# A change to a kernel

A Trainium2 kernel in Tile for eight cores. Each change is traced through the code before it is run; then its result is given, and at the end why.

## The inputs

From the reference program:

~~~python
D_MODEL = 1024
BATCH = 1
SEQ = 128
DEPTH = 1
DEC_BATCH = 1
DEC_SEQ = 512
PAST_LEN = 128
GRID_W = 64
D_HYENA = 1024
N_HEADS = 16
HEAD_DIM = 64
D_ATTN = N_HEADS * HEAD_DIM
WIN_ROWS_MAX = 8
WIN_COLS = 16
FILTER_EMB = 33
FILTER_BANDS = (FILTER_EMB - 1) // 2
FILTER_HIDDEN = 64
DECAY_TARGET = 1e-2
FAST_DECAY_PCT = 0.3
SLOW_DECAY_PCT = 1.5
MIN_DECAY = math.log(DECAY_TARGET) / SLOW_DECAY_PCT
MAX_DECAY = math.log(DECAY_TARGET) / FAST_DECAY_PCT
DECAY_SHIFT = 0.05
LN_EPS = 1e-5
ALPHA = (2.0 * DEPTH) ** 0.25
BETA = (8.0 * DEPTH) ** -0.25
D_IN = 4 * D_HYENA + 4 * D_ATTN + 2 * D_MODEL
NEG_INF = -1e30
kernel_name = "hyena_natten_gated_deepnorm_step"
~~~

The reference program's inputs, by name, type and shape, before any split over the cores:

~~~text
x_prompt: bfloat16 [1, 128, 1024]
x_sample: bfloat16 [1, 512, 1024]
c: bfloat16 [1, 1024]
cache_k: bfloat16 [1, 1, 128, 16, 64]
cache_v: bfloat16 [1, 1, 128, 16, 64]
c_ctx: bfloat16 [1024]
w_ada: bfloat16 [1, 1024, 3072]
b_ada: bfloat16 [1, 3072]
w_in: bfloat16 [1, 1024, 10240]
conv_w: bfloat16 [1, 3, 3072]
conv_b: bfloat16 [1, 3072]
filt_w1: bfloat16 [1, 33, 64]
filt_b1: bfloat16 [1, 64]
filt_w2: bfloat16 [1, 64, 64]
filt_b2: bfloat16 [1, 64]
filt_w3: bfloat16 [1, 64, 2048]
filt_freq: bfloat16 [1, 2, 64]
hyena_d: bfloat16 [1, 1024]
rpb: bfloat16 [1, 16, 15, 31]
w_bh: bfloat16 [1, 1024, 1024]
w_ba: bfloat16 [1, 1024, 1024]
w_out: bfloat16 [1, 1024, 1024]
ln_g: bfloat16 [1, 1024]
ln_b: bfloat16 [1, 1024]
~~~

## The kernel

This version passes the check below.

~~~python
import math
import ml_dtypes
import numpy as np
import concourse.bass as bass
from concourse import mybir
from concourse.replica_groups import get_cc_xor_peer_info
BF = mybir.dt.bfloat16
F32 = mybir.dt.float32
ACT = mybir.ActivationFunctionType
ALU = mybir.AluOpType
AX = mybir.AxisListType
MESH = ("core_a", "core_b", "hbm")
GROUPS = [list(range(8))]
NEG = -1e30
ALPHA = 2.0 ** 0.25
LN_EPS = 1e-5
BANDS = 16
def input_shard_spec():
    return {
        "cache_k": (None, None, None, MESH, None),
        "cache_v": (None, None, None, MESH, None),
        "rpb": (None, MESH, None, None),
        "hyena_d": (None, MESH),
        "c": (None, MESH),
        "c_ctx": (MESH,),
        "w_ada": (None, MESH, None),
    }
def bf(a):
    return np.ascontiguousarray(np.asarray(a, np.float64).astype(np.float32).astype(ml_dtypes.bfloat16))
def zfeat(L):
    t = np.linspace(0.0, 1.0, L).astype(np.float32).astype(np.float64)[:, None]
    bands = np.linspace(1e-4, BANDS - 1, BANDS).astype(np.float32).astype(np.float64)[None]
    w = 2.0 * math.pi * np.arange(L, dtype=np.float64)[:, None] / L
    return np.concatenate([t, np.cos(bands * w), -np.sin(bands * w)], axis=-1)
def make_consts():
    zs, zp = zfeat(512), zfeat(128)
    z = np.concatenate([zs[0::2], zs[1::2], zp], 0).T
    hi = bf(z).astype(np.float64)
    zc = bf(np.concatenate([hi, z - hi], 0).reshape(66, 8, 80).transpose(1, 0, 2).reshape(528, 80))
    deltas = np.abs(np.linspace(math.log(1e-2) / 1.5, math.log(1e-2) / 0.3, 1024))
    ts, tp = np.linspace(0, 1, 512), np.linspace(0, 1, 128)
    dec = np.concatenate(
        [
            (np.exp(-np.concatenate([ts[0::2], ts[1::2]])[:, None] * deltas) + 0.05) * 2.0 ** -9,
            (np.exp(-tp[:, None] * deltas) + 0.05) * 2.0 ** -7,
        ],
        0,
    )
    dec = bf(dec.reshape(5, 128, 8, 128).transpose(2, 1, 0, 3).reshape(8 * 128, 640))
    f = np.arange(256)
    t = np.arange(256)
    th = math.pi / 1024
    te = np.outer(2 * t, 2 * f + 1) * th
    to = np.outer(2 * t + 1, 2 * f + 1) * th
    tile2 = lambda m: m.reshape(2, 128, 256).transpose(1, 0, 2).reshape(128, 512)
    fw = [tile2(m) for m in (np.cos(te), np.sin(te), np.cos(to), np.sin(to))]
    iv = [tile2(m) for m in (np.cos(te).T, np.sin(te).T)]
    a = np.outer(np.arange(128), 2 * np.arange(128) + 1) * (math.pi / 256)
    xp = [np.cos(a), np.sin(a), np.cos(a).T, np.sin(a).T]
    dft = bf(np.concatenate(fw + iv + xp, 1))
    q2 = np.arange(128) % 16
    qc = (15 - q2)[:, None]
    kc24, kc32 = np.arange(24)[None], np.arange(32)[None]
    inw = lambda kc, c0: np.where((kc >= c0) & (kc < c0 + 16), 0.0, NEG)
    m0 = inw(kc24, np.clip(qc - 8, 0, 48))
    m1 = inw(kc32, qc)
    m3 = inw(kc24 + 40, np.clip(48 + qc - 8, 0, 48))
    al = bf(ALPHA).astype(np.float64)
    ey = np.eye(128)[:, 0:80]
    misc = bf(np.concatenate([np.eye(128), np.eye(128)[::-1], m0, m1, m3, al * ey, (ALPHA - al) * ey], 1))
    return zc, dec, dft, misc
def kernel(tc, ins, outs):
    nc = tc.nc
    zc_np, dec_np, dft_np, misc_np = make_consts()
    zc_d = nc.inline_tensor(zc_np, name="zc_const")
    dec_d = nc.inline_tensor(dec_np, name="dec_const")
    dft_d = nc.inline_tensor(dft_np, name="dft_const")
    misc_d = nc.inline_tensor(misc_np, name="misc_const")
    pad_d = nc.inline_tensor(np.zeros((1, 128), ml_dtypes.bfloat16), name="pad_const")
    w_in = ins["w_in"][0].rearrange("(k p) c -> p k c", p=128)
    x_p, x_s = ins["x_prompt"][0], ins["x_sample"][0]
    PE, AC, DV = mybir.EngineType.PE, mybir.EngineType.Activation, mybir.EngineType.DVE
    sync, vec, act, pool = nc.sync, nc.vector, nc.scalar, nc.gpsimd
    from contextlib import ExitStack
    with ExitStack() as es:
        sb = es.enter_context(tc.sbuf_pool(name="sb", bufs=1))
        wk = es.enter_context(tc.sbuf_pool(name="wk", bufs=3))
        dr = es.enter_context(tc.tile_pool(name="dr", bufs=1, space=bass.MemoryType.DRAM))
        pp = es.enter_context(tc.psum_pool(name="pp", bufs=1))
        NB = dict(mm=2, S=2, T=1, O=1, d=2)
        def bank(tag, dt=F32):
            return pp.tile([128, 512 if dt == F32 else 1024], dt, tag=tag, bufs=NB[tag], name="ps_" + tag)
        def mm(out, lhsT, rhs, start, stop):
            nc.tensor.matmul(out, lhsT, rhs, start=start, stop=stop)
        def tt(eng, out, a, b, op):
            eng.tensor_tensor(out=out, in0=a, in1=b, op=op)
        def ts(eng, out, a, s1, s2, op0, op1):
            eng.tensor_scalar(out=out, in0=a, scalar1=s1, scalar2=s2, op0=op0, op1=op1)
        def stt(out, a, s, b, op0, op1):
            vec.scalar_tensor_tensor(out=out, in0=a, scalar=s, in1=b, op0=op0, op1=op1)
        def ftile(name):
            return wk.tile([128, 640], F32, tag="f", bufs=5, name=name)
        cond = sb.tile([128, 2], BF, name="cond")
        early = sb.tile([128, 8192], BF, name="early", tag="early")
        xin = early[:, 0:5120].rearrange("p (n c) -> p n c", n=5)
        wada = early[:, 5120:7168].rearrange("p (j c) -> p j c", j=16)
        wadg = early[:, 7168:8192].rearrange("p (j c) -> p j c", j=8)
        misc = sb.tile([128, 496], BF, name="misc")
        ident, antid = misc[:, 0:128], misc[:, 128:256]
        masks = misc[:, 256:336]
        dalpha = misc[0:80, 336:496].rearrange("p (i t) -> p i t", i=2)
        rowb = sb.tile([24, 128], BF, name="rowb")
        rowf = sb.tile([8, 128], BF, name="rowf")
        rowc = sb.tile([16, 128], BF, name="rowc")
        zc = sb.tile([66, 80], BF, name="zc")
        w1d = sb.tile([66, 128], BF, name="w1d")
        w2d = sb.tile([128, 64], BF, name="w2d")
        warmz = sb.tile([128, 512], BF, name="warmz")
        modl = sb.tile([128, 32], F32, name="modl")
        modlg = sb.tile([128, 16], F32, name="modlg")
        vec.memset(warmz[:], 0.0)
        vec.memset(rowf[:], 0.0)
        vec.memset(rowc[:], 0.0)
        wa = ins["w_ada"][0].rearrange("p (j c) -> p j c", c=128)
        xsr = x_s.rearrange("(n p) d -> p n d", p=128)
        warm = sb.tile([80, 1], F32, name="warm")
        act.activation(warm[:], warmz[0:80, 0:1], ACT.Silu)
        act.dma_start(out=cond[:, 0:1], in_=ins["c"][0].rearrange("(p o) -> p o", o=1))
        sync.dma_start(out=wada, in_=wa[:, 0:16])
        sync.dma_start(out=cond[:, 1:2], in_=ins["c_ctx"][:].rearrange("(p o) -> p o", o=1))
        act.dma_start(out=misc[:], in_=misc_d[:, :])
        act.dma_start(out=rowb[:], in_=ins["b_ada"][0].rearrange("(j c) -> j c", c=128))
        ppid = pool.partition_id()
        pool.dma_start(out=zc[:], in_=zc_d[bass.ds(ppid * 66, 66), :])
        w1s, w2s = ins["filt_w1"][0], ins["filt_w2"][0]
        pool.dma_start(out=w1d[:, 0:64], in_=bass.AP(w1s.tensor, w1s.offset, [[0, 2], [64, 33], [1, 64]]))
        pool.dma_start(out=rowf[0:1, 0:64], in_=ins["filt_b1"][:, :])
        pool.dma_start(out=rowf[1:2, 0:64], in_=ins["filt_b2"][:, :])
        pool.dma_start(out=rowf[2:4, 0:64], in_=ins["filt_freq"][0])
        pool.dma_start(out=w2d[:], in_=bass.AP(w2s.tensor, w2s.offset, [[0, 2], [64, 64], [1, 64]]))
        for n in range(4):
            sync.dma_start(out=xin[:, n], in_=xsr[:, n])
        pid = sync.partition_id()
        pcol = pid * 128
        win = sb.tile([128, 10, 8, 128], BF, name="win")
        SEC = dict(v=0, x1=1, x0=2, gh=3, q=4, k=5, vv=6, ga=7, mh=8, ma=9)
        def load_w(*names):
            for n in names:
                s = SEC[n]
                sync.dma_start(out=win[:, s], in_=w_in[:, :, bass.ds(pcol + s * 1024, 128)])
        csil = sb.tile([128, 2], BF, name="csil")
        def mod_partial(out, w, n):
            ps = bank("d")
            for j in range(n):
                mm(ps[:, 2 * j : 2 * j + 2], w[:, j, :], csil[:], True, True)
            vec.tensor_copy(out=out[:], in_=ps[:, 0 : 2 * n])
        def gather(dst, src, kind="repeat", stream=None):
            pat = "R p f -> S p R f" if kind == "repeat" else "R P S F -> S P R F"
            with tc.collective(replica_groups=GROUPS, shared_outs=[dst], sems=1, stream=stream) as cc:
                (recv,) = cc.sems
                inc = cc.remote_dma_broadcast_einops(dst, src, remote_sem=recv, **{kind: pat})
                cc.wait_inc(recv, inc, acquire=[dst])
        es.enter_context(tc.manual_schedule(engines={PE, AC, DV}))
        for i in range(7):
            mm(bank("mm")[:, :], warmz[:, 0:128], warmz[:], True, True)
        act.activation(csil[:], cond[:], ACT.Silu)
        mod_partial(modl, wada, 16)
        modp = sb.tile([128, 8, 32], F32, name="modp")
        modpg = sb.tile([128, 8, 16], F32, name="modpg")
        gather(modp[:], modl[:])
        mark = dr.tile([1, 2], F32, name="mark")
        sync.dma_start(out=mark[:], in_=modl[0:1, 0:2])
        for i in range(2):
            kk = slice(4 * i, 4 * i + 4)
            sync.dma_start(out=win[:, 0, kk], in_=w_in[:, kk, bass.ds(pcol, 128)])
        sync.dma_start(out=xin[:, 4], in_=x_p)
        load_w("x1")
        sync.dma_start(
            out=rowc[0:9, :], in_=ins["conv_w"][0].rearrange("k (s c) -> (k s) c", s=3)[:, bass.ds(pcol, 128)]
        )
        sync.dma_start(
            out=rowc[9:12, :], in_=ins["conv_b"][0].rearrange("(s c) -> s c", s=3)[:, bass.ds(pcol, 128)]
        )
        sync.dma_start(out=rowc[12:13, :], in_=ins["hyena_d"][:, :])
        rp = dr.tile([1, 1184], BF, name="rp")
        sync.dma_start(out=rp[:, 0:64], in_=pad_d[:, 0:64])
        sync.dma_start(out=rp[:, 64 : 64 + 930], in_=ins["rpb"][:, :, :, :].rearrange("o h a b -> o (h a b)"))
        sync.dma_start(out=rp[:, 994:1122], in_=pad_d[:, :])
        load_w("q", "k")
        sync.dma_start(out=wadg, in_=wa[:, 16:24])
        load_w("vv", "ga")
        brow = sb.tile([128, 2, 256], BF, name="brow")
        rpa = rp[:]
        for r in range(8):
            src = bass.AP(rpa.tensor, rpa.offset + 64 - 8 + r * 31, [[1, 16], [465, 2], [1, 256]])
            sync.dma_start(out=brow[16 * r : 16 * r + 16, :, :], in_=src)
        ck = sb.tile([128, 128], BF, name="ck")
        cv = sb.tile([128, 128], BF, name="cv")
        sync.dma_start(out=ck[:], in_=ins["cache_k"][0, 0].rearrange("t h d -> t (h d)"))
        sync.dma_start(out=cv[:], in_=ins["cache_v"][0, 0].rearrange("t h d -> t (h d)"))
        load_w("x0")
        w3 = sb.tile([64, 2, 128], BF, name="w3")
        sync.dma_start(
            out=w3[:], in_=ins["filt_w3"][0].rearrange("h (s c) -> h s c", s=2)[:, :, bass.ds(pcol, 128)]
        )
        dec = sb.tile([128, 5, 128], BF, name="dec")
        sync.dma_start(out=dec[:], in_=dec_d[bass.ds(pcol, 128), :].rearrange("p (n c) -> p n c", n=5))
        dft = sb.tile([128, 3584], BF, name="dft")
        sync.dma_start(out=dft[:], in_=dft_d[:, :])
        load_w("gh", "mh", "ma")
        wbh = sb.tile([128, 8, 1024], BF, name="wbh")
        wba = sb.tile([128, 8, 1024], BF, name="wba")
        wout = sb.tile([128, 8, 1024], BF, name="wout")
        xres = sb.tile([80, 1024], BF, name="xres")
        lng = sb.tile([80, 2, 1024], BF, name="lng")
        def load_b(t, n):
            src = ins[n][0].rearrange("(k p) c -> p k c", p=128)
            for i in range(4):
                sync.dma_start(out=t[:, 2 * i : 2 * i + 2], in_=src[:, 2 * i : 2 * i + 2])
        load_b(wbh, "w_bh")
        load_b(wba, "w_ba")
        sync.dma_start(out=xres[0:64, :], in_=x_s[bass.ds(pid * 64, 64), :])
        sync.dma_start(out=xres[64:80, :], in_=x_p[bass.ds(pid * 16, 16), :])
        load_b(wout, "w_out")
        for i, n in enumerate(("ln_g", "ln_b")):
            row = ins[n][:, :]
            sync.dma_start(out=lng[:, i], in_=bass.AP(row.tensor, row.offset, [[0, 80], [1, 1024]]))
        hTs = sb.tile([128, 8, 512], BF, name="hTs")
        hTp = sb.tile([128, 8, 128], BF, name="hTp")
        def x_tile(n, eng):
            ps = bank(("mm", "mm", "S", "S", "d")[n], BF)
            for k in range(8):
                nc.tensor.transpose(ps[:, k * 128 : k * 128 + 128], xin[:, n, k * 128 : k * 128 + 128], ident)
            o, i = hTp[:] if n == 4 else hTs[:, :, n * 128 : n * 128 + 128], ps[:].rearrange("p (k t) -> p k t", k=8)
            if eng is act:
                act.copy(out=o, in_=i)
            else:
                vec.tensor_copy(out=o, in_=i)
        colb = sb.tile([128, 24], F32, name="colb")
        ps = bank("T", BF)
        nc.tensor.transpose(ps[:, 0:24], rowb[:], ident[0:24, 0:24])
        vec.tensor_copy(out=colb[:], in_=ps[:, 0:24])
        ts(vec, colb[:, 8:16], colb[:, 8:16], 1.0, 0.0, ALU.add, ALU.add)
        MAGIC = 1.5 * 2.0 ** 23
        colf = sb.tile([128, 8], F32, name="colf")
        fsc = sb.tile([128, 2], F32, name="fsc")
        s1 = sb.tile([128, 80], F32, name="s1")
        hl = sb.tile([128, 80], BF, name="hl")
        hfl = sb.tile([64, 80], BF, name="hfl")
        hf = sb.tile([64, 8, 80], BF, name="hf")
        def sin_layer(P, lhsT, rhs, layer, out):
            uu = wk.tile([128, 80], F32, tag="mlp", bufs=2, name="mlp_u")
            kk = wk.tile([128, 80], F32, tag="mlp", bufs=2, name="mlp_k")
            ps = bank("T")
            mm(ps[0:P, 0:80], lhsT, rhs, True, True)
            col = lambda t: t[0:P, layer : layer + 1]
            ts(vec, uu[0:P], ps[0:P, 0:80], col(colf), col(fsc), ALU.add, ALU.mult)
            ts(vec, kk[0:P], uu[0:P], MAGIC, MAGIC, ALU.add, ALU.subtract)
            tt(vec, uu[0:P], uu[0:P], kk[0:P], ALU.subtract)
            act.activation(out, uu[0:P], ACT.Sin, scale=6.283185)
        mod = sb.tile([128, 24, 2], F32, name="mod")
        def mod_sum(part, j0, n):
            vec.tensor_reduce(
                out=mod[:, j0 : j0 + n].rearrange("p j t -> p (j t)"), in_=part[:].rearrange("p r f -> p f r"),
                axis=AX.X, op=ALU.add,
            )
            tt(vec, mod[:, j0 : j0 + n], mod[:, j0 : j0 + n], colb[:, j0 : j0 + n, None].broadcast_to([128, n, 2]), ALU.add)
        x_tile(0, act)
        x_tile(1, vec)
        x_tile(2, act)
        mod_sum(modp, 0, 16)
        x_tile(3, vec)
        for k in range(8):
            ts(vec, hTs[:, k], hTs[:, k], mod[:, 8 + k, 0:1], mod[:, k, 0:1], ALU.mult, ALU.add)
        def project(name, tags=("mm", "d"), pause=False, prompt=True):
            s = SEC[name]
            a = bank(tags[0])
            for k in range(8):
                mm(a[:, :], win[:, s, k, :], hTs[:, k], k == 0, k == 7)
                if pause and k % 2 == 1 and k < 7:
                    yield None
            yield a
            if prompt:
                b = bank(tags[1])
                for k in range(8):
                    mm(b[:, 0:128], win[:, s, k, :], hTp[:, k], k == 0, k == 7)
                yield b
        def now(name, *tags):
            return list(project(name, tags or ("mm", "d")))
        colc = sb.tile([128, 16], F32, name="colc")
        cwc = lambda tap, s: colc[:, 3 * tap + s : 3 * tap + s + 1]
        cbc = lambda s: colc[:, 9 + s : 10 + s]
        dcol = colc[:, 12:13]
        deferred = []
        def settle(n):
            for _ in range(min(n, len(deferred))):
                deferred.pop(0)()
        def conv(name):
            return ftile("cv1"), sb.tile([128, 640], BF, name="cv_" + name)
        def conv_part(t, s, ps, o0, n):
            t1, o = t
            act.activation(t1[:, o0 : o0 + n], ps[:, 0:n], ACT.Identity, bias=cbc(s), scale=cwc(1, s))
            e = o0 + n - 1
            def left():
                stt(t1[:, o0 + 1 : e + 1], ps[:, 0 : n - 1], cwc(0, s), t1[:, o0 + 1 : e + 1], ALU.mult, ALU.add)
            def right():
                stt(o[:, o0:e], ps[:, 1:n], cwc(2, s), t1[:, o0:e], ALU.mult, ALU.add)
                pool.tensor_copy(out=o[:, e : e + 1], in_=t1[:, e : e + 1])
            if n == 512:
                deferred.append(left)
                deferred.append(right)
            else:
                deferred.append(lambda: (left(), right()))
        qT = sb.tile([128, 640], BF, name="qT")
        kT = sb.tile([128, 640], BF, name="kT")
        vT = sb.tile([128, 512], BF, name="vT")
        vt = sb.tile([128, 5, 128], BF, name="vt")
        kv = sb.tile([128, 2, 128], BF, name="kv")
        kvall = sb.tile([128, 8, 256], BF, name="kvall", tag="kvall")
        bias = sb.tile([128, 2, 640], BF, name="bias")
        ckT = sb.tile([128, 128], BF, name="ckT")
        gate_a = sb.tile([128, 640], BF, name="gate_a")
        gate_h = sb.tile([128, 640], BF, name="gate_h")
        send_a = sb.tile([128, 8, 80], BF, name="send_a")
        send_h = sb.tile([128, 8, 80], BF, name="send_h")
        send_m = sb.tile([128, 2, 8, 80], BF, name="send_m")
        recv_a = sb.tile([128, 8, 80], BF, name="recv_a")
        recv_h = sb.tile([128, 8, 80], BF, name="recv_h")
        recv_m = sb.tile([128, 2, 8, 80], BF, name="recv_m")
        gsel = sb.tile([128, 8, 80], F32, name="gsel")
        eps = sb.tile([80, 1], F32, name="eps")
        def key_order(out, ps):
            v = ps[:].rearrange("p (r c) -> p r c", c=64)
            vec.tensor_copy(
                out=out[:, 64:448].rearrange("p (b r c) -> p b r c", b=3, r=8),
                in_=v[:, :, 8:56].rearrange("p r (b c) -> p b r c", b=3),
            )
            for o, c0 in ((0, 0), (448, 56)):
                act.copy(out=out[:, o : o + 64].rearrange("p (r c) -> p r c", r=8), in_=v[:, :, c0 : c0 + 8])
        def silu_part(out, th, ps, o0, n):
            act.activation(th[:, o0 : o0 + n], ps[:, 0:n], ACT.Tanh, scale=0.5)
            deferred.append(
                lambda: stt(out[:, o0 : o0 + n], th[:, o0 : o0 + n], 1.0, ps[:, 0:n], ALU.add, ALU.mult)
            )
        vec.tensor_copy(out=rowf[:, 64:128], in_=rowf[:, 0:64])
        vec.tensor_copy(out=w1d[:, 64:128], in_=w1d[:, 0:64])
        pv, px, pq_ = project("v"), project("x1"), project("q", ("S", "O"))
        pva = next(pv)
        x_tile(4, act)
        for k in range(8):
            if k % 2:
                ts(pool, hTp[:, k], hTp[:, k], mod[:, 8 + k, 1:2], mod[:, k, 1:2], ALU.mult, ALU.add)
            else:
                act.activation(hTp[:, k], hTp[:, k], ACT.Identity, scale=mod[:, 8 + k, 1:2], bias=mod[:, k, 1:2])
        ps = bank("O", BF)
        nc.tensor.transpose(ps[:, 0:8], rowf[:], ident[0:8, 0:8])
        vec.tensor_copy(out=colf[:], in_=ps[:, 0:8])
        ts(vec, fsc[:], colf[:, 2:4], 1.0 / (2 * math.pi), 0.0, ALU.mult, ALU.add)
        pxa = next(px)
        sin_layer(128, w1d[:], zc[:], 0, s1[:])
        vec.tensor_copy(out=hl[:], in_=s1[:])
        tt(vec, hl[64:128], s1[64:128], hl[64:128], ALU.subtract)
        ps = bank("O", BF)
        nc.tensor.transpose(ps[:, 0:16], rowc[:], ident[0:16, 0:16])
        vec.tensor_copy(out=colc[:], in_=ps[:, 0:16])
        vh, x1 = conv("v"), conv("x1")
        conv_part(vh, 0, pva, 0, 512)
        settle(1)
        pqa = next(pq_)
        conv_part(x1, 1, pxa, 0, 512)
        act.activation(
            qT[:, 0:512].rearrange("p (g r c) -> p g r c", g=4, r=8),
            pqa[:].rearrange("p (r g c) -> p g r c", r=8, g=4), ACT.Copy, scale=0.125,
        )
        sin_layer(64, w2d[:], hl[:], 1, hfl[:])
        act.activation(warm[:], warmz[0:80, 0:1], ACT.Exp)
        gather(hf[:], hfl[:])
        settle(9)
        pvb = next(pv)
        conv_part(vh, 0, pvb, 512, 128)
        pxb = next(px)
        conv_part(x1, 1, pxb, 512, 128)
        settle(9)
        vh, x1 = vh[1], x1[1]
        u = sb.tile([128, 640], BF, name="u")
        pqb = next(pq_)
        act.activation(qT[:, 512:640], pqb[:, 0:128], ACT.Copy, scale=0.125)
        hfv = hf[:].rearrange("p r c -> p (r c)")
        pool.memset(eps[:], LN_EPS)
        a, b = now("k", "S", "O")
        key_order(kT, a)
        act.copy(out=kT[:, 512:640], in_=b[:, 0:128])
        mod_partial(modlg, wadg, 8)
        for h in range(2):
            for bo, w, ro, mo in (
                (0, 8, 8, 0), (64, 16, 16, 8), (192, 16, 0, 24), (320, 16, 16, 40), (448, 16, 0, 56), (576, 8, 16, 72),
            ):
                lo = max(ro - 8, 0)
                tt(
                    pool, bias[:, h, bo : bo + 8 * w].rearrange("p (r c) -> p r c", r=8),
                    brow[:, h, lo : lo + 248].rearrange("p (r c) -> p r c", c=31)[:, :, ro - lo : ro - lo + w],
                    masks[:, None, mo : mo + w].broadcast_to([128, 8, w]), ALU.add,
                )
        ps = bank("mm")
        for k in range(8):
            mm(ps[:, :], win[:, 6, k, :], hTs[:, k], k == 0, k == 7)
        key_order(vT, ps)
        ps = bank("d")
        for k in range(8):
            mm(ps[:, 0:256], hTp[:, k], win[:, 5:7, k, :], k == 0, k == 7)
        act.copy(out=kv[:].rearrange("p a c -> p (a c)"), in_=ps[:, 0:256])
        tt(vec, u[:], vh[:], x1[:], ALU.mult)
        ps = bank("T", BF)
        nc.tensor.transpose(ps[:, 0:128], ck[:], ident)
        act.copy(out=ckT[:], in_=ps[:, 0:128])
        ab_ga = now("ga", "mm", "d")
        ps = bank("O", BF)
        for i, (o, w) in enumerate(((64, 128), (192, 128), (320, 128), (0, 64), (448, 64))):
            nc.tensor.transpose(ps[0:w, i * 128 : i * 128 + 128], vT[:, o : o + w], ident)
        act.copy(out=vt[:, 0:3].rearrange("p a c -> p (a c)"), in_=ps[:, 0:384])
        act.copy(out=vt[0:64, 3:5].rearrange("p a c -> p (a c)"), in_=ps[0:64, 384:640])
        gather(modpg[:], modlg[:])
        gather(kvall[:], kv[:].rearrange("p a c -> p (a c)"))
        for i in range(2):
            sync.dma_start(
                out=outs[2 + i][0, 0].rearrange("t h d -> t (h d)").rearrange("t (r c) -> t r c", r=8),
                in_=kvall[:, :, i * 128 : i * 128 + 128],
            )
        th = ftile("th")
        silu_part(gate_a, th, ab_ga[0], 0, 512)
        silu_part(gate_a, th, ab_ga[1], 512, 128)
        settle(9)
        yall = sb.tile([80, 8192], BF, name="yall", tag="early")
        ysl = (slice(0, 256), slice(256, 512), slice(512, 1024))
        yv = [yall[:, 8 * t.start : 8 * t.stop].rearrange("p (r c) -> p r c", r=8) for t in ysl]
        FW = dft[:, 0:2048].rearrange("p (m k f) -> p m k f", m=4, k=2)
        IV = dft[:, 2048:3072].rearrange("p (m k t) -> p m k t", m=2, k=2)
        XP = dft[:, 3072:3584].rearrange("p (m f) -> p m f", m=4)
        H = sb.tile([128, 2, 2, 2, 128], BF, name="H")
        Hp = sb.tile([128, 2, 128], BF, name="Hp")
        U = sb.tile([128, 2, 2, 2, 128], BF, name="U")
        Up = sb.tile([128, 2, 128], BF, name="Up")
        pq = sb.tile([128, 5, 2, 128], BF, name="pq")
        uT = sb.tile([128, 5, 128], BF, name="uT")
        wpq = sb.tile([64, 3, 128], BF, name="wpq")
        hfz = sb.tile([64, 2, 128], BF, name="hfz")
        flat = lambda t, i: t[:, i].rearrange("p a b c -> p (a b c)")
        def half_transform(par, rhs):
            ps = bank("d")
            for cs in range(2):
                for ft in range(2):
                    o = ps[:, (cs * 2 + ft) * 128 : (cs * 2 + ft) * 128 + 128]
                    for kt in range(2):
                        mm(o, FW[:, 2 * par + cs, kt, ft * 128 : ft * 128 + 128], rhs(2 * par + kt, cs), kt == 0, kt == 1)
            return ps
        def transform(out, outp, rhs):
            e = ftile("tre")
            ps = half_transform(0, rhs)
            act.copy(out=e[:, 0:512], in_=ps[:])
            yield
            ps = half_transform(1, rhs)
            tt(vec, flat(out, 0), e[:, 0:512], ps[:], ALU.add)
            tt(vec, flat(out, 1), e[:, 0:512], ps[:], ALU.subtract)
            yield
            ps = bank("d")
            for cs in range(2):
                mm(ps[:, cs * 128 : cs * 128 + 128], XP[:, cs], rhs(4, cs), True, True)
            act.copy(out=outp[:].rearrange("p a c -> p (a c)"), in_=ps[:, 0:256])
            yield
        def hyena():
            pool.memset(hfz[:], 0.0)
            vec.tensor_copy(out=hfz[:, 0, 0:1], in_=hfv[:, 0:1])
            vec.tensor_copy(out=hfz[:, 1, 0:1], in_=hfv[:, 512:513])
            tt(pool, wpq[:, 0], w3[:, 0], w3[:, 1], ALU.add)
            tt(pool, wpq[:, 1], w3[:, 0], w3[:, 1], ALU.subtract)
            ts(pool, wpq[:, 2], w3[:, 1], -1.0, 0.0, ALU.mult, ALU.add)
            ps = bank("d", BF)
            for n in range(4):
                par, kt = n // 2, n % 2
                nc.tensor.transpose(
                    ps[:, n * 128 : n * 128 + 128],
                    u[:, 0:512].rearrange("p (t e) -> p t e", e=2)[:, kt * 128 : kt * 128 + 128, par], ident,
                )
            nc.tensor.transpose(ps[:, 512:640], u[:, 512:640], ident)
            act.copy(out=uT[:].rearrange("p a c -> p (a c)"), in_=ps[:, 0:640])
            yield
            for ns in ((0, 1), (2, 3), (4,)):
                ps = bank("d")
                for i, n in enumerate(ns):
                    z = {0: 0, 4: 1}.get(n)
                    o = 256 * i
                    mm(ps[:, o : o + 256], hfv[:, n * 128 : n * 128 + 128], wpq[:, 0:2].rearrange("p s c -> p (s c)"), True, z is None)
                    if z is not None:
                        mm(ps[:, o : o + 128], hfz[:, z], wpq[:, 2], False, True)
                w = len(ns)
                tt(
                    vec, pq[:, ns[0] : ns[0] + w], ps[:, 0 : 256 * w].rearrange("p (n s c) -> p n s c", n=w, s=2),
                    dec[:, ns[0] : ns[0] + w, None, :].broadcast_to([128, w, 2, 128]), ALU.mult,
                )
                yield
            yield from transform(U, Up, lambda n, cs: uT[:, n])
            yield from transform(H, Hp, lambda n, cs: pq[:, n, cs])
        def cmul(eng, out, A0, B0, A1, B1, op, shape, tag):
            t0 = wk.tile(shape, BF, tag=tag, bufs=4, name=tag)
            t1 = wk.tile(shape, BF, tag=tag, bufs=4, name=tag)
            tt(eng, t0[:], A0, B0, ALU.mult)
            tt(eng, t1[:], A1, B1, ALU.mult)
            tt(eng, out, t0[:], t1[:], op)
        Y = sb.tile([128, 2, 2, 2, 128], BF, name="Y")
        Yp = sb.tile([128, 2, 128], BF, name="Yp")
        def spectrum():
            AB = sb.tile([128, 2, 2, 2, 128], BF, name="AB")
            sh = [128, 2, 2, 128]
            cmul(pool, AB[:, :, 1], U[:, :, 0], H[:, :, 1], U[:, :, 1], H[:, :, 0], ALU.add, sh, "cm")
            cmul(vec, AB[:, :, 0], U[:, :, 0], H[:, :, 0], U[:, :, 1], H[:, :, 1], ALU.subtract, sh, "cm")
            yield
            sp = [128, 128]
            tt(vec, Y[:, 0, 0], AB[:, 0, 0], AB[:, 1, 0], ALU.add)
            tt(vec, Y[:, 1, 0], AB[:, 0, 0], AB[:, 1, 0], ALU.subtract)
            cmul(vec, Yp[:, 0], Up[:, 0], Hp[:, 0], Up[:, 1], Hp[:, 1], ALU.subtract, sp, "cmp")
            cmul(pool, Yp[:, 1], Up[:, 0], Hp[:, 1], Up[:, 1], Hp[:, 0], ALU.add, sp, "cmp")
            yield
            tt(vec, Y[:, 0, 1], AB[:, 0, 1], AB[:, 1, 1], ALU.add)
            tt(vec, Y[:, 1, 1], AB[:, 0, 1], AB[:, 1, 1], ALU.subtract)
            yield
        yh = ftile("yh")
        def inverse():
            ps = bank("d")
            for par in range(2):
                o = ps[:, par * 256 : par * 256 + 256]
                i = 0
                for ri in range(2):
                    for ft in range(2):
                        mm(o, Y[:, par, ri, ft], IV[:, ri, ft] if par == 0 else FW[:, 2 + ri, ft], i == 0, i == 3)
                        i += 1
            stt(
                yh[:, 0:512].rearrange("p (t e) -> p e t", e=2), u[:, 0:512].rearrange("p (t e) -> p e t", e=2),
                dcol, ps[:].rearrange("p (e t) -> p e t", e=2), ALU.mult, ALU.add,
            )
            stt(
                send_h[:, :, 0:64], yh[:, 0:512].rearrange("p (s c) -> p s c", s=8), 0.5,
                gate_h[:, 0:512].rearrange("p (s c) -> p s c", s=8), ALU.mult, ALU.mult,
            )
            yield
            ps = bank("d")
            for ri in range(2):
                mm(ps[:, 0:128], Yp[:, ri], XP[:, 2 + ri], ri == 0, ri == 1)
            stt(yh[:, 512:640], u[:, 512:640], dcol, ps[:, 0:128], ALU.mult, ALU.add)
            stt(
                send_h[:, :, 64:80], yh[:, 512:640].rearrange("p (s c) -> p s c", s=8), 0.5,
                gate_h[:, 512:640].rearrange("p (s c) -> p s c", s=8), ALU.mult, ALU.mult,
            )
            gather(recv_h[:], send_h[:], "rearrange")
            yield
        st = {}
        def sample(name):
            for r in project(name, pause=True, prompt=False):
                if r is None:
                    yield
            if name == "x0":
                st["x0"] = conv("x0")
                conv_part(st["x0"], 2, r, 0, 512)
            elif name == "gh":
                st["th"] = ftile("th")
                silu_part(gate_h, st["th"], r, 0, 512)
                deferred.append(lambda: tt(vec, gate_h[:, 0:512], gate_h[:, 0:512], st["x0"][1][:, 0:512], ALU.mult))
            else:
                j = ("mh", "ma").index(name)
                act.activation(
                    send_m[:, j, :, 0:64], r[:].rearrange("p (s c) -> p s c", s=8), ACT.Tanh, scale=0.5
                )
                gather(recv_m[:, j], send_m[:, j], "rearrange")
            yield
        def prompts():
            ps = bank("mm")
            for i, name in enumerate(("x0", "gh", "mh", "ma")):
                for k in range(8):
                    mm(ps[:, 128 * i : 128 * i + 128], win[:, SEC[name], k, :], hTp[:, k], k == 0, k == 7)
                if i == 1:
                    yield
            conv_part(st["x0"], 2, ps, 512, 128)
            silu_part(gate_h, st["th"], ps[:, 128:256], 512, 128)
            deferred.append(lambda: tt(vec, gate_h[:, 512:640], gate_h[:, 512:640], st["x0"][1][:, 512:640], ALU.mult))
            act.activation(
                send_m[:, :, :, 64:80], ps[:, 256:512].rearrange("p (j s c) -> p j s c", j=2, s=8), ACT.Tanh, scale=0.5
            )
            yield
        A_, B_, C_, U0, U7 = (vt[:, i] for i in range(5))
        WIN = (
            (0, 192, 0, [(64, 128, A_), (192, 128, cv), (0, 64, U0)]),
            (64, 256, 192, [(0, 128, A_), (128, 128, B_), (256, 128, cv)]),
            (192, 256, 192, [(0, 128, B_), (128, 128, C_), (256, 128, cv)]),
            (320, 192, 448, [(0, 128, C_), (192, 128, cv), (128, 64, U7)]),
        )
        tiles = [(g, h) for g in (4, 0, 1, 2, 3) for h in range(2)]
        def scores(i):
            g, h = tiles[i]
            S = bank("S")
            hs = slice(64 * h, 64 * h + 64)
            if g == 4:
                nk = 128
                mm(S[:, 0:128], qT[hs, 512:640], kT[hs, 512:640], True, True)
            else:
                k0, n, b0, _ = WIN[g]
                q = qT[hs, g * 128 : g * 128 + 128]
                nk = n + 128
                mm(S[:, 0:n], q, kT[hs, k0 : k0 + n], True, False)
                mm(S[:, 0:n], antid, bias[:, h, b0 : b0 + n], False, True)
                mm(S[:, n:nk], q, ckT[hs], True, True)
            nmx = wk.tile([128, 1], F32, tag="nmx", name="nmx")
            vec.tensor_reduce(out=nmx[:], in_=S[:, 0:nk], axis=AX.X, op=ALU.max, negate=True)
            P = wk.tile([128, 384], BF, tag="P", bufs=4, name="P")
            rs = wk.tile([128, 1], F32, tag="rs", bufs=4, name="rs")
            act.activation(P[:, 0:nk], S[:, 0:nk], ACT.Exp, bias=nmx[:], accum_out=rs[:])
            st[i] = [P, rs, nk]
        def norm(i):
            P, rs, nk = st[i]
            ri = wk.tile([128, 1], F32, tag="ri", name="ri")
            vec.reciprocal(out=ri[:], in_=rs[:])
            ts(vec, P[:, 0:nk], P[:, 0:nk], ri[:], 0.0, ALU.mult, ALU.add)
        def chunks_of(i):
            g, _ = tiles[i]
            return [(0, 128, kv[:, 1])] if g == 4 else WIN[g][3]
        def flip(i):
            P, _, _ = st[i]
            ch = chunks_of(i)
            T = bank("T", BF)
            for j, (c, n, _) in enumerate(ch):
                nc.tensor.transpose(T[0:n, j * 128 : j * 128 + 128], P[:, c : c + n], ident)
            PT = wk.tile([128, 3, 128], BF, tag="PT", name="PT")
            nf = sum(1 for c in ch if c[1] == 128)
            act.copy(out=PT[:, 0:nf].rearrange("p a c -> p (a c)"), in_=T[:, 0 : nf * 128])
            if nf < len(ch):
                act.copy(out=PT[0:64, nf], in_=T[0:64, nf * 128 : nf * 128 + 128])
            st[i].append(PT)
        def values(i):
            g, h = tiles[i]
            PT = st[i][3]
            if h == 0:
                st["O"] = bank("O")
            O = st["O"]
            ch = chunks_of(i)
            for j, (_, n, vs) in enumerate(ch):
                mm(O[64 * h : 64 * h + 64, 0:128], vs[0:n, 64 * h : 64 * h + 64], PT[0:n, j], j == 0, j == len(ch) - 1)
            if h == 1:
                if g == 4:
                    o, gt = send_a[:, :, 64:80], gate_a[:, 512:640].rearrange("p (r c) -> p r c", r=8)
                else:
                    o = send_a[:, :, 16 * g : 16 * g + 16]
                    gt = gate_a[:, 0:512].rearrange("p (r c) -> p r c", r=8)[:, :, 16 * g : 16 * g + 16]
                stt(o, O[:, 0:128].rearrange("p (r c) -> p r c", r=8), 0.5, gt, ALU.mult, ALU.mult)
        def rows():
            for v in yv:
                pool.memset(v[:, 1:8], 0.0)
            mod_sum(modpg, 16, 8)
            for sl, n, t in ((slice(0, 64), 64, 0), (slice(64, 80), 16, 1)):
                ts(pool, gsel[:, :, sl], mod[:, 16:24, t : t + 1].broadcast_to([128, 8, n]), 0.5, 0.0, ALU.mult, ALU.add)
            yield
        mT = sb.tile([128, 8, 80], BF, name="mT")
        th_ = sb.tile([128, 8, 80], F32, name="th_")
        tmp = sb.tile([128, 8, 80], F32, name="tmp")
        def branch_mm(pa, w, rv, jc0, jcs):
            for jc in jcs:
                o = (jc - jc0) * 80
                for R in range(8):
                    mm(pa[:, o : o + 80], w[:, R, jc * 128 : jc * 128 + 128], rv[:, R], R == 0, R == 7)
        def branch_out(pa, j, jg):
            sl = slice(jg * 4, jg * 4 + 4)
            stt(
                (th_, tmp)[j][:, sl], recv_m[:, j, sl], 1.0, pa[:, 0:320].rearrange("p (j t) -> p j t", j=4),
                ALU.add, ALU.mult,
            )
            if j:
                tt(vec, mT[:, sl], tmp[:, sl], th_[:, sl], ALU.add)
        def branch(w, rv, j, jg, tag):
            pa = bank(tag)
            branch_mm(pa, w, rv, jg * 4, range(jg * 4, jg * 4 + 4))
            branch_out(pa, j, jg)
        def first_branch():
            for jg in range(2):
                pa = bank("mm")
                branch_mm(pa, wbh, recv_h, jg * 4, (jg * 4, jg * 4 + 1))
                yield
                branch_mm(pa, wbh, recv_h, jg * 4, (jg * 4 + 2, jg * 4 + 3))
                branch_out(pa, 0, jg)
                yield
        def chain(*gens):
            for gen in gens:
                yield from gen()
        extra = chain(hyena, spectrum, inverse)
        fill = chain(lambda: sample("x0"), lambda: sample("gh"), prompts, rows, lambda: sample("mh"), lambda: sample("ma"), first_branch)
        def work():
            for c in "ff" + "ef" * 8 + "eef" * 4 + "f" * 20:
                next(extra if c == "e" else fill, None)
                yield
        todo = work()
        nt = len(tiles)
        spent, total = 0, 35
        slots = 3 * (nt + 3)
        def step(slot):
            nonlocal spent
            while spent * slots < total * (slot + 1):
                spent += 1
                next(todo, None)
                settle(1)
        for i in range(nt + 3):
            if i < nt:
                scores(i)
            if 1 <= i <= nt:
                norm(i - 1)
            step(3 * i)
            if 2 <= i <= nt + 1:
                flip(i - 2)
            step(3 * i + 1)
            if i >= 3:
                values(i - 3)
            step(3 * i + 2)
        gather(recv_a[:], send_a[:], "rearrange", stream="a")
        for _ in todo:
            settle(9)
        branch(wba, recv_a, 1, 0, "S")
        for jc, tag in ((4, "S"), (6, "T")):
            pa = bank(tag)
            branch_mm(pa, wba, recv_a, jc, (jc, jc + 1))
            sl = slice(jc, jc + 2)
            stt(
                tmp[:, sl], recv_m[:, 1, sl], 1.0, pa[:, 0:160].rearrange("p (j t) -> p j t", j=2),
                ALU.add, ALU.mult,
            )
            tt(vec, mT[:, sl], tmp[:, sl], th_[:, sl], ALU.add)
        rT = sb.tile([128, 8, 80], BF, name="rT")
        bst = sb.tile([80, 3, 6], F32, name="bst")
        act.activation(warm[:], eps[:], ACT.Sqrt)
        pr = [bank("d"), bank("d")]
        for h in range(2):
            for i in range(2):
                mm(pr[h][0:80, :], dalpha[:, i], xres[:, 512 * h : 512 * h + 512], i == 0, False)
        def w_out(ks, tag, jgroups):
            po = bank(tag)
            order = [(k, jc) for js in jgroups for k in ks for jc in js]
            for i, (k, jc) in enumerate(order):
                o = (k - ks[0]) * 80
                mm(po[:, o : o + 80], wout[:, jc, k * 128 : k * 128 + 128], mT[:, jc], i == 0, i == len(order) - 1)
            sl = slice(ks[0], ks[-1] + 1)
            tt(vec, rT[:, sl], po[:, 0 : 80 * len(ks)].rearrange("p (k t) -> p k t", k=len(ks)), gsel[:, sl], ALU.mult)
        def token_major(ks):
            for k in ks:
                o = (k % 4) * 128
                mm(pr[k // 4][0:80, o : o + 128], rT[:, k], ident, False, k % 4 == 3)
        w_out(range(0, 4), "O", (range(0, 4), (4, 5), (6, 7)))
        w_out(range(4, 6), "mm", (range(8),))
        token_major(range(0, 4))
        vec.bn_stats(out=bst[:, 0], in_=pr[0][0:80, :])
        w_out(range(6, 8), "mm", (range(8),))
        token_major(range(4, 8))
        for i in range(2):
            vec.bn_stats(out=bst[:, 1 + i], in_=pr[1][0:80, 256 * i : 256 * i + 256])
        mv = sb.tile([80, 2], F32, name="mv")
        vec.bn_aggr(out=mv[:], in_=bst[:])
        rstd = sb.tile([80, 2], F32, name="rstd")
        y = sb.tile([80, 1024], BF, name="y")
        y0 = sb.tile([80, 256], F32, name="y0")
        act.activation(rstd[:, 0:1], mv[:, 1:2], ACT.Sqrt, bias=eps[:])
        stt(y0[:], pr[0][0:80, 0:256], mv[:, 0:1], lng[:, 0, 0:256], ALU.subtract, ALU.mult)
        vec.reciprocal(out=rstd[:, 0:1], in_=rstd[:, 0:1])
        ts(pool, rstd[:, 1:2], mv[:, 0:1], rstd[:, 0:1], -1.0, ALU.mult, ALU.mult)
        stt(y[:, 0:256], y0[:], rstd[:, 0:1], lng[:, 1, 0:256], ALU.mult, ALU.add)
        for sl, src in ((ysl[1], pr[0][0:80, 256:512]), (ysl[2], pr[1][0:80, 0:512])):
            act.activation(y[:, sl], src, ACT.Identity, scale=rstd[:, 0:1], bias=rstd[:, 1:2])
            tt(vec, y[:, sl], y[:, sl], lng[:, 0, sl], ALU.mult)
            tt(vec, y[:, sl], y[:, sl], lng[:, 1, sl], ALU.add)
        with tc.collective(replica_groups=GROUPS, shared_outs=[yall[:]], sems=3) as cc:
            for arm in tc.SwitchCoreId([mybir.EngineType.Pool]):
                rank = arm.logical % 8
                if rank:
                    to = get_cc_xor_peer_info(arm.logical, rank, node_id_4=arm.node_id_4)
                    for c in range(3):
                        cc.remote_dma(
                            yv[c][:, rank], y[:, ysl[c]], remote_sem=cc.sems[c], pid=to.peer_pid,
                            routing_id=to.peer_routing_id, dma_engine_mask=to.peer_dma_mask,
                        )
                else:
                    cc.wait_entry_barrier(synchronizes=[yall[:]])
                    senders = [get_cc_xor_peer_info(arm.logical + r, r, node_id_4=arm.node_id_4) for r in range(1, 8)]
                    inc = sum(bin(s.peer_dma_mask).count("1") for s in senders)
                    for c in range(3):
                        cc.wait_inc(cc.sems[c], inc, acquire=[yv[c]])
        o1 = outs[1][0].rearrange("(r p) d -> p r d", p=64)
        o0 = outs[0][0].rearrange("(r p) d -> p r d", p=16)
        act.dma_start(out=o1[:, 0], in_=y[0:64])
        act.dma_start(out=o0[:, 0], in_=y[64:80])
        for c in range(3):
            sync.dma_start(out=o1[:, 1:8, ysl[c]], in_=yv[c][0:64, 1:8])
            act.dma_start(out=o0[:, 1:8, ysl[c]], in_=yv[c][64:80, 1:8])
~~~

## The check

Each version is built for the chip and then run in the instruction-level simulator with its race detector on. The run must end, and the outputs must be finite and agree with the reference within bounds. A version can fail by a data race, a semaphore race, a deadlock, NaN or inf, wrong values, a read of memory that it has not written, or a refusal by the build. The simulator fills memory that was never written with NaN and refuses most reads of bytes that still belong to an earlier tile. Tile gives a tile its slot at its first write; tiles of one tag take their slots in the order in which the code first writes them, while other ready work may be reordered; a deadlock over slots is found when the kernel is built.

## Change 1, to the kernel above

~~~diff
--- before.py
+++ after.py
@@ -160,7 +160,7 @@
                 (recv,) = cc.sems
                 inc = cc.remote_dma_broadcast_einops(dst, src, remote_sem=recv, **{kind: pat})
                 cc.wait_inc(recv, inc, acquire=[dst])
-        es.enter_context(tc.manual_schedule(engines={PE, AC, DV}))
+        es.enter_context(tc.manual_schedule(engines={PE, AC, DV, mybir.EngineType.Pool}))
         for i in range(7):
             mm(bank("mm")[:, :], warmz[:, 0:128], warmz[:], True, True)
         act.activation(csil[:], cond[:], ACT.Silu)
@@ -207,7 +207,7 @@
         sync.dma_start(out=dec[:], in_=dec_d[bass.ds(pcol, 128), :].rearrange("p (n c) -> p n c", n=5))
         dft = sb.tile([128, 3584], BF, name="dft")
         sync.dma_start(out=dft[:], in_=dft_d[:, :])
-        load_w("gh", "mh", "ma")
+        load_w("mh", "ma", "gh")
         wbh = sb.tile([128, 8, 1024], BF, name="wbh")
         wba = sb.tile([128, 8, 1024], BF, name="wba")
         wout = sb.tile([128, 8, 1024], BF, name="wout")
@@ -561,7 +561,6 @@
                 st["x0"] = conv("x0")
                 conv_part(st["x0"], 2, r, 0, 512)
             elif name == "gh":
-                st["th"] = ftile("th")
                 silu_part(gate_h, st["th"], r, 0, 512)
                 deferred.append(lambda: tt(vec, gate_h[:, 0:512], gate_h[:, 0:512], st["x0"][1][:, 0:512], ALU.mult))
             else:
@@ -572,6 +571,7 @@
                 gather(recv_m[:, j], send_m[:, j], "rearrange")
             yield
         def prompts():
+            st["th"] = ftile("th")
             ps = bank("mm")
             for i, name in enumerate(("x0", "gh", "mh", "ma")):
                 for k in range(8):
@@ -688,7 +688,7 @@
             for gen in gens:
                 yield from gen()
         extra = chain(hyena, spectrum, inverse)
-        fill = chain(lambda: sample("x0"), lambda: sample("gh"), prompts, rows, lambda: sample("mh"), lambda: sample("ma"), first_branch)
+        fill = chain(lambda: sample("x0"), prompts, lambda: sample("mh"), lambda: sample("ma"), lambda: sample("gh"), rows, first_branch)
         def work():
             for c in "ff" + "ef" * 8 + "eef" * 4 + "f" * 20:
                 next(extra if c == "e" else fill, None)
~~~

### Trace

1. The diff, hunk by hunk.
   - `manual_schedule` gains Pool, so Pool work keeps its written order.
   - `load_w("mh", "ma", "gh")` permutes three loads into `win` sections 8, 9, 3.
   - `st["th"] = ftile("th")` (tag `f`, 5 slots) leaves the "gh" arm of `sample`.
   - It enters the top of `prompts`.
   - `fill` becomes x0, prompts, mh, ma, gh, rows, first_branch. This touches `gate_h`, `send_m`, `recv_m`, the "mm" banks and `deferred`.

2. Pool order. Does an early Pool instruction need something written later? Startup DMAs come before the scope. Afterwards Pool has, among others, the odd-k `hTp` scalings, the conv end copies, `bias`, `wpq`, `cmul`, `rows`, and possibly the collectives' work. The operands of the `bias` adds are `brow` and `masks`, loaded on the sync and act queues. The `cmul` inputs U and H come from Activation and Vector lines written earlier. Any receive waits stand in the same order on all eight cores, and each send precedes its wait. No cycle appears.

3. Weight loads. `win` has a separate section per name, and `prompts` reads all four sections through tracked accesses. Each load is written before its matmuls, so the permutation only alters arrival time.

4. `st["th"]`. Is it set before use? `prompts` now runs ahead of `sample("gh")`, and both write disjoint columns, 512:640 then 0:512. The name exists at each use. Slots of tag `f`: the two `cv1` and the gate_a `th` are finished by `settle(9)`. Later come `cv1` of x0, `th`, two `tre` and `yh`, five tiles for five slots even if none is freed. This closes.

5. "mm" banks. x0 takes one at fill step 1, prompts the other at step 5, mh the first again at 7. The x0 readers `left` and `right` are settled one per work step, just after fill step 4 and the next extra step, ahead of step 7. The readers of the prompts bank are settled by about step 7, ahead of ma at step 11. No matmul waits on a reader written behind it.

6. Step counts of `fill`. `sample` pauses at k = 1, 3, 5 and once at its end: four steps. `prompts` takes two, `rows` one, `first_branch` four. Before: x0 1–4, gh 5–8, prompts 9–10, rows 11, mh 12–15, ma 16–19. After: x0 1–4, prompts 5–6, mh 7–10, ma 11–14, gh 15–18, rows 19, first_branch 20–23.

7. Step counts of `extra`. `hyena` yields once after `uT`, three times for `pq`, three for U and three for H: steps 1–10. `spectrum` has three, 11–13. `inverse` has two, 14 and 15.

8. Interleaving by `"ff" + "ef" * 8 + "eef" * 4 + "f" * 20`. After "ff" and eight "ef", 8 e and 10 f have run. The "eef" groups give e9 e10 f11, e11 e12 f12, e13 e14 f13, e15 e16 f14. So e14 runs with 12 fill steps done, and e15 with 13.

9. Who has written `gate_h` by e14? `prompts` wrote `gate_h[:, 512:640]` after f6 through `deferred`. Columns 0:512 are written only by `silu_part(gate_h, st["th"], r, 0, 512)` and its following multiply, now at f18. Yet e14 issues the `stt` into `send_h[:, :, 0:64]` with `gate_h[:, 0:512].rearrange("p (s c) -> p s c", s=8)` as an input. Before the change, gh ended at f8, so the same read followed its writer.

10. Could scheduling move the write ahead? Both are Vector instructions, Vector is under `manual_schedule`, and a later write to bytes already read is ordered after that read. `gate_h` has its own `sb` buffer, and nothing else fills columns 0:512. The read on e14 therefore meets never-written bytes on every schedule.

11. Does the result matter? `gather(recv_h[:], send_h[:], "rearrange")` at e15 sends them on, and `first_branch` feeds them to `wbh` matmuls, so the NaN fill would spread to all the outputs. `e15` itself reads 512:640, which is written.

12. Forecast: the Pool ordering, banks and slots close. The certain fault is the `inverse` read of `gate_h[:, 0:512]` before any write, four or more fill steps early. NaN downstream is its consequence; the read of unwritten memory comes first.

Verdict before the run: it reads memory that it has not written, or goes out of bounds (chance of passing: 3 in 100).

### Result

The version read memory that it had not written, or went out of bounds.

~~~text
concourse.bass_interp.WorkerFailure: Worker process crashed during simulation: 1 (exit code 1), 2 (exit code 1), 3 (exit code 1), 4 (exit code 1), 5 (exit code 1), 6 (exit code 1), 7 (exit code 1), 8 (exit code 1)
Worker 1 raised RuntimeError: Attempt to read data for sbuf tensor gate_h_321 (id: 54) accessed memory that's uninitialized
(The other workers' errors are in this exception's `raised`, and on stderr.)
~~~

## Trying a fix

Step 9 found it: the unwritten `gate_h_321` is the `gate_h` whose columns 0:512 e14 reads before f18. The new `fill` order sets this off. Re-timing `work` keeps that order: e14 must follow both deferred writes of f18, and e15 must precede `first_branch` at f20.

~~~diff
--- before.py
+++ after.py
@@ -691,5 +691,5 @@
         fill = chain(lambda: sample("x0"), prompts, lambda: sample("mh"), lambda: sample("ma"), lambda: sample("gh"), rows, first_branch)
         def work():
-            for c in "ff" + "ef" * 8 + "eef" * 4 + "f" * 20:
+            for c in "ff" + "ef" * 13 + "f" * 4 + "ee" + "f" * 20:
                 next(extra if c == "e" else fill, None)
                 yield
~~~

After 13 `ef` pairs come f16 to f19, then e14 and e15. The `settle(1)` after f18 writes the silu and the one after f19 the multiply, so `gate_h` is complete. The `recv_h` gather, at work step 34, precedes its first reader at step 35. The `mm` and `d` banks still find their readers written earlier. The remaining risk is the new collective order, mh, ma, h, a, with Pool kept in program order. Chance of passing: 82 in 100.

The patched version passed the check.

The run confirms this schedule in the simulator; the patched version was not run on a chip. The patch cures the order and keeps every line of the change. It moves e14 from item 26 to 33 and e15 from 28 to 34, so no fill step stands between the `recv_h` gather and its first reader. Placing `sample("gh")` directly after `prompts` in `fill` is another place to mend (not run).

## Why change 1 failed

A later write to bytes already read is ordered after that read, so a consumer in another generator must be issued after the last deferred write of the bytes it takes. In the passing kernel gh ended at item 14, well ahead of the 14th `extra` step at item 26; only that spacing protected the read.

A chip would be harmed: the Trainium skill's PSUM page calls VectorE's queue strict FIFO, so the `stt` would multiply in leftover bytes (not run).

The trace in hindsight. The forecast was right. Steps 8 and 9 decided it.

Step 11 is false in "spread to all the outputs": tokens stay separate columns or rows through `branch_mm`, `w_out`, `token_major` and the norm, so leftover bytes reach only the sample tokens, 64 on each core and 512 in all, which are `outs[1]`. The prompt rows and the `kvall` outputs do not read them.

Step 2's "Any receive waits" is a guess: `wait_inc` by default executes nothing and holds no engine. The patched version, which keeps the Pool entry, the load order and the moved `th`, passed, so those doubts close for the simulator.

To carry over. When generators that share buffers are reordered against a fixed interleaving string, count each producer's last step, including its deferred work, against the consumer's step in that string.
